# A change to a kernel

A Trainium2 kernel in raw Bass. Each change is traced through the code before it is run; then its result is given, and at the end why.

## The inputs

From the reference program:

~~~python
D_MODEL = 2048
BATCH = 1
SEQ = 256
DEPTH = 1
DEC_BATCH = 8
DEC_SEQ = 8
PAST_LEN = 2048
PAGE_SIZE = 128
CONV_W = D_MODEL // 4
NSA_W = D_MODEL // 2
MLSTM_W = D_MODEL // 4
MIX_W = CONV_W + NSA_W + MLSTM_W
CONV_K = 3
HEAD_DIM = 64
NSA_HEADS = NSA_W // HEAD_DIM
NSA_KV_HEADS = 4
NSA_GROUP = NSA_HEADS // NSA_KV_HEADS
CMP_STRIDE = 16
CMP_BLOCK = 2 * CMP_STRIDE
SEL_BLOCK = 64
SEL_TOPN = 16
WINDOW = 512
SEL_QBLOCK = 64
WIN_QBLOCK = 128
MLSTM_HEADS = 4
MLSTM_DH = MLSTM_W // MLSTM_HEADS
MLSTM_CHUNK = 64
PEER_HEADS = 8
PEER_NKEYS = 128
PEER_EXPERTS = PEER_NKEYS * PEER_NKEYS
PEER_DKEY = 256
PEER_TOPK = 16
PEER_TBLOCK = 128
RMS_EPS = 1e-6
MASK_BIG = 1e9
SPLIT_SIZES = (CONV_W, CONV_W, CONV_W, NSA_W, 6 * NSA_KV_HEADS * HEAD_DIM, 3 * NSA_HEADS,
               MLSTM_W, MLSTM_W, MLSTM_W, MLSTM_W, MLSTM_HEADS, MLSTM_HEADS)
IN_COLS = sum(SPLIT_SIZES)
kernel_name = 'hymba_conv_nsa_mlstm_peer_step'
~~~

The reference program's inputs, by name, type and shape:

~~~text
x_prompt: float32 [1, 256, 2048]
x_sample: float32 [8, 8, 2048]
cache_nsa_kv: float32 [1, 160, 128, 4, 4, 64]
state_win_kv: float32 [1, 8, 512, 2, 4, 64]
state_conv: float32 [1, 8, 2, 512]
state_mlstm_C: float32 [1, 8, 4, 128, 128]
state_mlstm_n: float32 [1, 8, 4, 128]
state_mlstm_m: float32 [1, 8, 4]
page_table: int32 [8, 16]
norm1_g: float32 [1, 2048]
w_in: float32 [1, 2048, 6200]
conv_w: float32 [1, 3, 512]
mlstm_gate_b: float32 [1, 2, 4]
mlstm_norm_g: float32 [1, 512]
w_out: float32 [1, 2048, 2048]
norm2_g: float32 [1, 2048]
peer_wq: float32 [1, 2048, 2048]
peer_subkeys: float32 [1, 8, 2, 128, 128]
peer_u: float32 [1, 16384, 2048]
peer_v: float32 [1, 16384, 2048]
final_norm_g: float32 [2048]
~~~

## The kernel

This version passes the check below. Parts that the changes do not touch are left out, as marked.

~~~python
from contextlib import ExitStack
import numpy as np
import concourse.bass as bass
from concourse import mybir
F32 = mybir.dt.float32
I32 = mybir.dt.int32
BF16 = mybir.dt.bfloat16
U32 = mybir.dt.uint32
ALU = mybir.AluOpType
ACT = mybir.ActivationFunctionType
AX = mybir.AxisListType.X
P = 128
D = 2048
SEQ, DEC_B, DEC_S = 256, 8, 8
# ... lines 15 to 19 left out
WIN = 512
# ... lines 21 to 33 left out
ZC = 6200
TILES = 3
ROWS = [128, 128, 64]
KT = D // P
# ... lines 38 to 41 left out
KS = KT // NSLOT
# ... lines 43 to 66 left out
    before = [slot[:p].count(b) for p, b in enumerate(slot)]
# ... lines 68 to 115 left out
def bc(ap, shape):
    return ap.to_broadcast(shape)
def hybrid_step(nc, at, ncol, const, x_prompt, x_sample, cache_nsa_kv, state_win_kv, state_conv, state_mlstm_C,
                state_mlstm_n, state_mlstm_m, page_table, norm1_g, w_in, conv_w, mlstm_gate_b, mlstm_norm_g,
                w_out, norm2_g, peer_wq, peer_subkeys, peer_u, peer_v, final_norm_g,
                y_prompt, y_sample, p_rows, p_win, p_conv, p_C, p_n, p_m,
                s_rows, s_win, s_conv, s_C, s_n, s_m,
                new_kv, conv_ext, branch_out, x1_rows, z_rows):
    with ExitStack() as ctx:
        def sem(name):
            return ctx.enter_context(nc.semaphore(name))
# ... lines 127 to 132 left out
        R_X = R_PROD + D // 2
        R_XT = R_X + D
        R_Y = R_XT + D
        R_SKT = R_Y + D
        R_RING = R_SKT + D
        R_Z = R_RING + NSLOT * KS * WC
# ... lines 139 to 147 left out
        X, XT, Y = mem(R_X, D), mem3(R_XT, KT, P), mem(R_Y, D)
        QP = mem3(R_Y, 16, P)
        RING = mem(R_RING, NSLOT * KS * WC).rearrange("p (s k n) -> p s k n", s=NSLOT, k=KS)
        TAILW = mem3(R_RING, KT, TAIL)
        Z = [mem(R_Z, ZC), mem(R_Z + ZC, ZC), mem(R_Z, ZC)]
        G2B = [z[:, 0:D] for z in Z]
        XS, XTS = mem(R_Z + ZC, D), mem3(R_X + 1024, KT, 64)
# ... lines 155 to 160 left out
        ACC = [mem(R_ACC, D), mem(R_Z + ZC, D), X]
# ... lines 162 to 218 left out
            return small(a * b).rearrange("p (a b) -> p a b", a=a)
        G1T, G2T, GB = small(KT), small(KT), small(8)
        ss, rstd = small(4), small(4)
        WAITED = small(1)
        GATE = small(48)
        PT_ROW = small(128).bitcast(I32)
        smx, ssum, srec = small(4), small(4), small(4)
        blk, blkw, blkb, top8 = small(33), small(33), small(33), small(8)
        pmx, psm, pfac = small3(2, 4), small3(2, 4), small3(2, 4)
        cmx, csm = small(16), small(16)
        ILOG, FLOG, BCUM, GLOG, MMAX, MT1, MT2, MLAST, MNEW, WL, SSQ, BM = (small3(TILES, MH) for _ in range(12))
        M0, M0B, DEN, EX, QN = small(MH), small(MH), small(2), small(2), small(8)
        DECD, DECB = small3(MH, DEC_B), small3(MH, DEC_B)
        NT, NO = small(32), small(36)
        EIDX, GG = small3(TILES, EXPERTS).bitcast(I32), small3(TILES, EXPERTS)
        DOTS = small(EXPERTS)
# ... lines 235 to 241 stand in the diff
        ld_xs, a_zs, st_z, ld_z = sem("sample_x_in"), sem("sample_z_staged"), sem("sample_z_stored"), sem("sample_z_in")
        st_kv, st_out = sem("new_kv_stored"), sem("outputs_stored")
        t_qk, v_qk = sem("qk_transposed"), sem("qkt_stored")
        pages_in, pv_in, win_in, vnew_in = sem("pages_in"), sem("page_values_in"), sem("window_in"), sem("new_values_in")
        v_qb, t_cmp, a_cmp, t_kt, a_kt = sem("qb_ready"), sem("cmp_kv_done"), sem("cmp_kv_stored"), sem("keys_transposed"), sem("keys_stored")
        t_wins, t_small, t_sel = sem("win_scores_done"), sem("cmp_new_scores_done"), sem("sel_scores_done")
        v_winm, v_cmpm, v_selm = sem("win_masked"), sem("cmp_max_ready"), sem("sel_masked")
        a_p, v_pc, t_imp = sem("sample_exp_done"), sem("cmp_probs_ready"), sem("importance_done")
        t_pt, a_pt, t_pv, v_or = sem("probs_transposed"), sem("probs_t_stored"), sem("values_done"), sem("branch_rows_ready")
        st_or, ld_os, a_gate = sem("branch_rows_stored"), sem("branch_rows_in"), sem("gate_exp_done")
        v_crep, t_pc, v_pck, t_pcs, v_pcm, a_pce = (sem("compress_repeated"), sem("pcmp_kv_done"), sem("pcmp_kv_stored"),
                                                    sem("pcmp_scores_done"), sem("pcmp_masked"), sem("pcmp_exp_done"))
        v_pcp, t_pct, v_pct, t_pcv, v_pcy = sem("pcmp_probs_ready"), sem("pcmp_transposed"), sem("pcmp_t_stored"), sem("pcmp_values_done"), sem("pcmp_y_ready")
        t_us, v_um, a_ue, t_ut, a_ut, t_uv, v_uy = (sem("unit_scores_done"), sem("unit_masked"), sem("unit_exp_done"),
                                                    sem("unit_transposed"), sem("unit_t_stored"), sem("unit_values_done"), sem("unit_y_ready"))
# ... lines 257 to 269 left out
        ld_g2, ld_gf, ld_sk, t_sk, v_sk, a_qp, t_sc, a_sc = (
            sem("norm2_g_in"), sem("final_g_in"), sem("subkeys_in"), sem("subkeys_transposed"), sem("subkeys_t_stored"),
            sem("peer_q_stored"), sem("key_scores_done"), sem("key_scores_stored"))
        v_cd, a_cd, v_route, v_acc0 = sem("candidates_shifted"), sem("gates_exp"), sem("routes_ready"), sem("peer_sum_starts")
# ... lines 274 to 286 left out
        rows = lambda t: slice(0, ROWS[t])
# ... lines 288 to 304 left out
        def sample_nsa(pe):
            ident, comp = k_("ident"), k_("compress")
            pe.sem_inc(t_pv, 7)
            with pe.Fori(0, DEC_B) as b:
# ... lines 309 to 352 left out
                def turn(n):
                    bank = 4 + n % 2
                    if n == 0:
                        last = nc.tensor.transpose(ps[:, bank, 0:128], PC, ident)
                    elif n == 1:
                        pe.wait_ge(a_p, b * 3 + 2)
                        for w in range(4):
                            last = nc.tensor.transpose(ps[:, bank, w * 128:w * 128 + 128], SW[:, w * 128:w * 128 + 128], ident)
                    elif n == 2:
                        pe.wait_ge(a_p, b * 3 + 3)
                        nc.tensor.transpose(ps[0:8, bank, 0:128], SW[:, 512:520], ident)
                        last = nc.tensor.transpose(ps[0:8, bank, 128:256], SS[:, 2048:2056], ident)
                    else:
                        for q in range(4):
                            o = (n - 3) * 512 + q * 128
                            last = nc.tensor.transpose(ps[:, bank, q * 128:q * 128 + 128], SS[:, o:o + 128], ident)
# ... lines 369 to 445 left out
                pe.wait_ge(a_ut, UT0[t] + (t + 1) * (n + 1))
                if n >= 2:
                    pe.wait_ge(v_uy, NU * t + n - 1)
                for g in range(GRP):
                    for kt in range(t + 1):
                        o = ZKV + 512 * br + 256 + kv * 64
                        last = nc.tensor.matmul(ps[:, 6 + n % 2, g * 64:g * 64 + 64], PPT[:, kt, g * P:g * P + P],
                                                Z[kt][:, o:o + 64], start=(kt == 0), stop=(kt == t))
                last.then_inc(t_uv, 1)
        @block.sync
        def _(sp):
            sp.dma_start(KONST, const).then_inc(ld_const, 16)
            sp.dma_start(GB, mlstm_gate_b.rearrange("a b h -> a (b h)").to_broadcast([P, 8])).then_inc(ld_small, 16)
            sp.dma_start(PT_ROW[0:1, :], page_table.rearrange("(a b) g -> a (b g)", a=1)).then_inc(ld_pt, 16)
            x_rows = [x_prompt[0, 0:P], x_prompt[0, P:SEQ], x_sample.rearrange("b s d -> (b s) d")]
            ext_rows = [conv_ext[0:258], conv_ext[0:258], conv_ext[258:338].rearrange("(b s) n -> b s n", s=10)]
            for t in range(TILES):
                r = rows(t)
                if t < 2:
                    if t:
                        sp.wait_ge(v_acc0, 1)
# ... lines 467 to 490 stand in the diff
                kv = Z[t][r, ZKV:ZKV + 1536]
                if t < 2:
                    q = slice(P * t, P * t + P)
                    sp.dma_start(p_rows[0, 0, q].rearrange("p a h d -> p (a h d)"), kv[:, 0:1024]).then_inc(st_out, 16)
                    sp.dma_start(p_win[0, 0, q].rearrange("p a h d -> p (a h d)"), kv[:, 1024:1536]).then_inc(st_out, 16)
                else:
                    sp.dma_start(new_kv, kv).then_inc(st_kv, 16)
                    sp.dma_start(s_rows[0].rearrange("b s a h d -> (b s) (a h d)"), kv[:, 0:1024]).then_inc(st_out, 16)
                    def pages(b, part, done, which=range(NPAGE)):
                        for g in which:
                            page = sp.value_load(PT_ROW[0:1, bass.ds(b * NPAGE + g, 1)], min_val=0, max_val=cache_nsa_kv.shape[1] - 1)
                            sp.dma_start(PAGES[g][:, part], cache_nsa_kv[0].rearrange("g p a h d -> g p (a h d)")[bass.ds(page, 1)]
                                         .rearrange("g p n -> (g p) n")[:, part]).then_inc(done, 16)
                    def window(b):
                        for w in range(4):
                            sp.dma_start(WINP[w], state_win_kv[0].rearrange("b (w p) a h d -> b w p (a h d)", p=P)[bass.ds(b, 1), w]
# ... lines 507 to 548 left out
                if t < 2:
                    sp.dma_start(ext[2 + P * t:2 + P * t + P], u).then_inc(st_u, 16)
                    sp.wait_ge(st_u, 32 + 16 * t)
                    if t == 1:
                        sp.dma_start(p_conv[0, 0], ext[256:258]).then_inc(st_out, 16)
                    for j, o in ((0, ZQ + 512), (1, CH)):
                        sp.dma_start(Z[t][:, o:o + 512], ext[P * t + j:P * t + j + P]).then_inc(ld_u, 16)
                else:
# ... lines 557 to 559 left out
                    sp.dma_start(s_conv[0], ext[:, 8:10]).then_inc(st_out, 16)
# ... lines 561 to 568 left out
                if t == 1:
# ... lines 570 to 573 left out
                    sp.dma_start(p_n[0, 0], N32[32:36]).then_inc(st_out, 16)
                    sp.dma_start(p_m[0], MNEW[0:1, 1]).then_inc(st_out, 16)
                if t == 2:
                    sp.wait_ge(st_or, 48 * DEC_B + 48)
                    for n in range(3):
                        sp.dma_start(OS[n][0:64], branch_out[n].rearrange("b q h d -> (b q) (h d)")).then_inc(ld_os, 16)
                    sp.dma_start(MC[3], state_mlstm_C[0].rearrange("b h d e -> h d b e")[3]).then_inc(ld_mc, 16)
                    out_weights(4, 12)
                    for h in range(MH):
                        sp.wait_ge(v_c, MH + h + 1)
                        sp.dma_start(s_C[0].rearrange("b h d e -> h d b e")[h], MC[h]).then_inc(st_c, 16)
                    sp.wait_ge(v_no, 2)
                    sp.dma_start(s_n[0].rearrange("b h d -> (b h) d"), N32[0:32]).then_inc(st_out, 16)
                    for b in range(DEC_B):
                        sp.dma_start(s_m[0, b:b + 1], MNEW[8 * b:8 * b + 1, 2]).then_inc(st_out, 16)
                sp.wait_ge(v_y, t + 1)
                if t == 2:
                    sp.wait_ge(st_c, 16 * 2 * MH)
                sp.dma_start(X[r], x_rows[t]).then_inc(ld_xr, 16)
                sp.dma_start(G2B[t], norm2_g.to_broadcast([P, D])).then_inc(ld_g2, 16)
                for w, n0 in ((w_out, 0), (peer_wq, 16)):
                    for n in range(12 if w is w_out else 0, 16):
                        sp.wait_ge(w_used, W1[t] + n0 + n - 3)
# ... lines 597 to 604 stand in the diff
                    sp.wait_ge(v_x1, 8)
                    sp.dma_start(x1_rows[0], X).then_inc(st_x1, 16)
            sp.wait_ge(st_c, 16 * 2 * MH)
            sp.dma_start(ACC[1], x1_rows[0]).then_inc(ld_x1, 16)
            sp.dma_start(GFB, final_norm_g.rearrange("(a n) -> a n", a=1).to_broadcast([P, D])).then_inc(ld_gf, 16)
            for t in range(TILES):
                sp.wait_ge(v_out, t + 1)
                out = y_prompt[0, P * t:P * t + P] if t < 2 else y_sample.rearrange("b s d -> (b s) d")
                sp.dma_start(out, ACC[t][rows(t)]).then_inc(st_out, 16)
            sp.wait_ge(st_out, 16 * 23)
        @block.tensor
        def _(pe):
            ident, ones, comp = k_("ident"), k_("ones"), k_("compress")
            pe.wait_ge(ld_const, 16)
            def transposed(t, src, done, bank=0):
                r = ROWS[t]
                for j in range(4):
                    for q in range(4):
                        k = 4 * j + q
                        last = nc.tensor.transpose(ps[:, bank + j, q * P:q * P + r], src[0:r, k * P:(k + 1) * P], ident[0:r, 0:r])
                    last.then_inc(done, 1)
            stepped = [0]
            def row_step(bank=0):
                x = stepped[0]
                p = ON_PE[x]
                pe.wait_ge(g_in[SLOT[p]], 16 * BEFORE[p] + 16)
                pe.wait_ge(a_diag, x + 1)
                for j in range(4):
                    last = nc.tensor.matmul(ps[:, bank + j, :], DIAG[:, x % NDIAG], BUF[SLOT[p]][:, j * WC:j * WC + WC],
                                            start=(x in PE_AT), stop=(x + 1 in PE_AT))
                last.then_inc(p_used, 1)
                stepped[0] += 1
# ... lines 637 to 651 stand in the diff
                            pe.wait_ge(a_z, 13 * t + i + 1)
                            if t:
                                pe.wait_ge(a_zs, i + 1)
                        elif t == 0:
                            banks = (2 + i % 2,)
                            pe.wait_ge(a_z, 4 + max(i - 1, Z_FIRST))
                        else:
                            banks = (2, 3)
                            pe.wait_ge(a_z, 13 + 4 + i)
                            pe.wait_ge(a_zs, 4 + i)
                        if i < NFULL:
                            pe.wait_ge(w_slot[s], 4 * W0[t] + 16 * i + 16)
                        else:
                            pe.wait_ge(w_tail, 16 * t + 16)
                        steps = range(KS * s, KS * s + KS) if i < NFULL else range(KT)
                        weights = lambda k: RING[:, s, k - KS * s, :] if i < NFULL else TAILW[:, k, :]
                        n = WC if i < NFULL else TAIL
                        for k in steps:
                            last = nc.tensor.matmul(ps[:, banks[0], 0:n], XT[:, k, :], weights(k), start=(k == 0), stop=(k == KT - 1))
                        for k in steps if t else ():
                            for x in range(2):
                                last = nc.tensor.matmul(ps[64 * x:64 * x + 64, banks[1], 0:n // 2], XTS[:, k, :], weights(k)[:, x * (n // 2):(x + 1) * (n // 2)],
                                                        start=(k == 0), stop=(k == KT - 1))
                        last.then_inc(w_used if i < NFULL else z_done, 1)
                    filled = [0]
                    def fill():
                        z_part(Z_FIRST + filled[0] // NSLOT, filled[0] % NSLOT)
                        filled[0] += 1
                    for i in range(Z_FIRST):
                        for s in range(NSLOT):
                            z_part(i, s)
# ... lines 683 to 688 stand in the diff
                    last = nc.tensor.transpose(ps[:, Q_BANKS[t][n // 4], (n % 4) * P:(n % 4) * P + r], z[0:r, o:o + P], ident[0:r, 0:r])
                    if n % 4 == 3:
                        last.then_inc(t_qk, 1)
                def mlstm_qk():
                    for n, o in ((0, ZMQ), (1, ZMK)):
                        for h in range(MH):
                            last = nc.tensor.transpose(ps[:, 6 + n, h * P:h * P + r], z[0:r, o + h * P:o + h * P + P], ident[0:r, 0:r])
                        last.then_inc(t_mt, 1)
                if t < 2:
                    fill()
                pe.wait_ge(v_qk, 9 * t + 9)
                if t == 2:
                    pe.wait_ge(v_flush, 1)
                    sample_nsa(pe)
                else:
                    prompt_nsa(pe, t, fill)
# ... lines 705 to 723 left out
                def out_part(n):
# ... lines 725 to 727 left out
                    for j in range(KS):
                        last = nc.tensor.matmul(ps[0:r, 4 + c, :], XT[:, KS * Y_ORDER[i] + j, 0:r], RING[:, c, j, :],
# ... lines 730 to 748 left out
                for h in range(MH):
                    hh = MH * t + h
                    vals = [Z[u][0:ROWS[u], ZMV + h * P:ZMV + h * P + P] for u in tiles]
# ... lines 752 to 829 left out
                def pair_scores(c):
                    pe.wait_ge(a_qp, 4 * t + c + 1)
                    if c >= 2:
                        pe.wait_ge(a_sc, 4 * t + c - 1)
# ... lines 834 to 836 left out
                def query_transposed(c):
                    pe.wait_ge(a_q2, c + 1)
                    if c >= 2:
                        pe.wait_ge(a_sc, 4 * t + c - 1)
# ... lines 841 to 843 left out
                if t == 2:
                    for c in range(4):
                        if c >= 2:
                            pe.wait_ge(a_q2, c - 1)
                        for s in range(NSLOT):
# ... lines 849 to 851 left out
                            for k in range(KS):
                                last = nc.tensor.matmul(ps[0:64, 4 + c % 2, :], XT[:, KS * s + k, 0:64], RING[:, s, k, :],
# ... lines 854 to 866 left out
                for c in range(4):
                    if c >= 2:
                        pe.wait_ge(a_qp, 4 * t + c - 1)
                    for s in range(NSLOT):
# ... lines 871 to 873 left out
                        for j in range(4):
                            for k in range(KS):
                                last = nc.tensor.matmul(ps[:, 4 + c % 2, j * P:j * P + r], RING[:, s, k, j * P:j * P + P], XT[:, KS * s + k, 0:r],
# ... lines 877 to 886 left out
        def _(act):
            act.sem_inc(a_z, 4)
            act.sem_inc(a_zs, 4)
            def gelu_exp(t):
                act.wait_ge(v_ge, t + 1)
                nc.scalar.activation(GE1[:, 0:COLS[t]], GE1[:, 0:COLS[t]], ACT.Exp, scale=-GELU_C).then_inc(a_ge, 1)
            def first_square(u):
                act.wait_ge(ld_x, 16 * u + 16) if u < 2 else act.wait_ge(ld_xs, 16)
                if u:
                    act.wait_ge(a_own, u + 1)
                nc.scalar.activation(XSQ[rows(u)], (X, X, XS)[u][rows(u)], ACT.Square, accum_out=ss[rows(u), N1[u]]).then_inc(a_own, 1)
            def first_root(u):
                act.wait_ge(v_rstd1, R1[u])
                nc.scalar.activation(rstd[rows(u), N1[u]], ss[rows(u), N1[u]], ACT.Sqrt).then_inc(a_own, 1)
            def first_scale(u):
                x = (X, X, XS)[u][rows(u)]
                act.wait_ge(v_rstd1, R2[u])
                nc.scalar.activation(x, x, ACT.Copy, scale=rstd[rows(u), N1[u]]).then_inc(a_xn, 1)
                act.wait_ge(a_xn, u + 1)
            diags = [0]
            def weight_diags(n):
                for x in range(diags[0], diags[0] + n):
# ... lines 909 to 911 left out
                    nc.scalar.activation(DIAG[:, x % NDIAG], k_("ident"), ACT.Copy, scale=GG[:, 0, c:c + 1]).then_inc(a_diag, 1)
                diags[0] += n
            for t in range(TILES):
                m, r, z = ROWS[t], rows(t), Z[t]
                if t == 0:
                    first_square(0)
                    first_root(0)
                    first_scale(0)
# ... lines 920 to 938 left out
                nc.scalar.activation(GATE[r], z[r, ZG:ZG + 48], ACT.Exp, scale=-1.0).then_inc(a_gate, 1)
                def out_gate():
                    nc.scalar.activation(z[r, ZMO:ZMO + 512], z[r, ZMO:ZMO + 512], ACT.Exp, scale=-1.0).then_inc(a_sig, 1)
                def mlstm_qk():
                    if t == 1:
                        act.wait_ge(st_z, 32 * 13)
                    for bank, out in ((6, MQT[:, :, 0:m]), (7, MKT[:, :, P * (t % 2):P * (t % 2) + m])):
                        act.wait_ge(t_mt, 2 * t + 1 + bank // 7)
                        nc.scalar.copy(out, ps[:, bank].rearrange("p (h n) -> p h n", h=MH)[:, :, 0:m]).then_inc(a_mt, 1)
                if t < 2:
                    act.wait_ge(v_pcm, t + 1)
                    nc.scalar.activation(PCM, PCM, ACT.Exp, scale=SCALE).then_inc(a_pce, 1)
                    z_out(Z_FIRST)
                    def unit_exp(n):
                        act.wait_ge(v_um, NU * t + n + 1)
                        for g in range(GRP):
                            row = PP[:, n % 2, g, 0:(t + 1) * P]
                            nc.scalar.activation(row, row, ACT.Exp, bias=pmx[:, n % 2, g:g + 1], scale=SCALE,
# ... lines 957 to 974 left out
                else:
                    out_gate()
                    with act.Fori(0, DEC_B // 2) as bb:
                        for x in range(2):
# ... lines 979 to 983 left out
                            def keys(g):
# ... lines 985 to 989 left out
                                bank = (4, 2)[g % 2]
                                nc.scalar.copy((KTG, PTB)[g % 2], ps[:, bank:bank + 2, :]).then_inc(a_kt, 1)
# ... lines 992 to 1003 left out
                            nc.scalar.activation(PC[:, 0:127], PC[:, 0:127], ACT.Exp, bias=smx[:, 0:1], scale=SCALE,
# ... lines 1005 to 1007 left out
                            nc.scalar.activation(SW, SW, ACT.Exp, bias=smx[:, 2:3], scale=SCALE, accum_out=ssum[:, 2:3]).then_inc(a_p, 1)
# ... lines 1009 to 1013 left out
                            nc.scalar.activation(SS, SS, ACT.Exp, bias=smx[:, 1:2], scale=SCALE, accum_out=ssum[:, 1:2]).then_inc(a_p, 1)
# ... lines 1015 to 1018 left out
                def yt_stored(i):
                    j = Y_ORDER[i]
                    act.wait_ge(t_y, 4 * t + i + 1)
                    nc.scalar.copy(XT[:, 4 * j:4 * j + 4, 0:m], ps[:, y_bank(t, i)].rearrange("p (q n) -> p q n", q=4)[:, :, 0:m]).then_inc(a_yt, 1)
# ... lines 1023 to 1026 left out
                nc.scalar.activation(MT2[r, t], MT2[r, t], ACT.Exp, scale=-1.0).then_inc(a_mf, 1)
# ... lines 1028 to 1042 left out
                    nc.scalar.activation(WL[:, 0:2], WL[:, 0:2], ACT.Exp).then_inc(a_wl, 1)
                if t == 2:
                    act.wait_ge(v_wl, 3)
                    nc.scalar.activation(WL[r, 2], WL[r, 2], ACT.Exp).then_inc(a_wl, 1)
                    nc.scalar.activation(MT1[r, 2], MT1[r, 2], ACT.Exp).then_inc(a_wl, 1)
                act.wait_ge(v_ssq, t + 1)
                nc.scalar.activation(SSQ[r, t], SSQ[r, t], ACT.Sqrt).then_inc(a_ssq, 1)
                for i in range(2, 4):
                    yt_stored(i)
                act.wait_ge(v_x1, 4 * t + 4)
                nc.scalar.activation(Y[r], X[r], ACT.Square, accum_out=ss[r, 1:2]).then_inc(a_ss2, 1)
                act.wait_ge(v_ss2, 2 * t + 1)
                nc.scalar.activation(rstd[r, 1:2], ss[r, 1:2], ACT.Sqrt).then_inc(a_ss2, 1)
                act.wait_ge(v_ss2, 2 * t + 2)
                nc.scalar.activation(H[t][r], X[r], ACT.Copy, scale=rstd[r, 1:2]).then_inc(a_h, 1)
                for k in range(KT):
# ... lines 1059 to 1064 stand in the diff
                        act.wait_ge(v_route, 4 * t + c - 1)
                    nc.scalar.copy(SC[c % 2][r], ps[r, 6 + c % 2].rearrange("p (q n) -> p q n", q=4)).then_inc(a_sc, 1)
                for c in range(4):
                    act.wait_ge(w_used, W1[t] + 16 + 4 * c + 4)
                    if t == 2:
                        if c >= 2:
                            act.wait_ge(t_q2, c - 1)
                        nc.scalar.copy(QTOK[0:64, c % 2], ps[0:64, 4 + c % 2, :]).then_inc(a_q2, 1)
                        act.wait_ge(t_q2, c + 1)
                    bank = 6 + c % 2 if t == 2 else 4 + c % 2
                    nc.scalar.copy(QP[:, 4 * c:4 * c + 4, 0:m], ps[:, bank].rearrange("p (j n) -> p j n", j=4)[:, :, 0:m]).then_inc(a_qp, 1)
                    if t and c < 3:
                        weight_diags(PE_PLAN[c + 1])
                    elif t:
                        weight_diags(NDIAG)
                    if t == 2:
# ... lines 1081 to 1099 stand in the diff
            for t in range(TILES):
                r = rows(t)
                act.wait_ge(v_x2, t + 1)
                nc.scalar.activation(JUNK[t % 2][r], ACC[t][r], ACT.Square, accum_out=ss[r, t:t + 1]).then_inc(a_ss3, 1)
                act.wait_ge(v_ss3, t + 1)
                nc.scalar.activation(rstd[r, t:t + 1], ss[r, t:t + 1], ACT.Sqrt).then_inc(a_ss3, 1)
        @block.vector
        def _(dve):
            cnt = Counts(dve)
            taken = [0]
            def own(ins, plain=False):
                cnt.own(ins, v_own)
                if plain:
                    nc.vector.memset(WAITED, 0.0)
            def take(n):
                for p in ON_DVE[taken[0]:taken[0] + n]:
# ... lines 1116 to 1118 left out
                    if kind == "u":
                        nc.vector.tensor_tensor_reduce(out=PROD, in0=rows_in, in1=H[t], scale=1.0, scalar=0.0, op0=ALU.mult,
# ... lines 1121 to 1144 left out
            def add_tensor_sums(group, bank):
                dve.wait_ge(p_used, PE_AT[group + 1])
                for j in range(4):
                    a = ACC[0][:, j * WC:j * WC + WC]
                    own(nc.vector.tensor_tensor(a, a, ps[:, bank + j], ALU.add))
# ... lines 1150 to 1160 left out
            def first_mean(u):
                dve.wait_ge(a_own, R1[u])
                nc.vector.tensor_scalar(ss[rows(u), N1[u]], ss[rows(u), N1[u]], 1.0 / D, EPS, ALU.mult, ALU.add).then_inc(v_rstd1, 1)
            def first_rstd(u):
                dve.wait_ge(a_own, R2[u])
                nc.vector.reciprocal(rstd[rows(u), N1[u]], rstd[rows(u), N1[u]]).then_inc(v_rstd1, 1)
            def besides_head(t, h):
                r, z = rows(t), Z[t]
# ... lines 1169 to 1198 left out
            def route_pair(t, c):
                m, r, sets, hs = ROWS[t], rows(t), slice(4 * c, 4 * c + 4), slice(2 * c, 2 * c + 2)
# ... lines 1201 to 1205 left out
                own(nc.vector.tensor_tensor(CAND[r].rearrange("p h (i j) -> p h i j", i=TOPK), bc(tv(0).unsqueeze(3), [m, 2, TOPK, TOPK]),
                                            bc(tv(1).unsqueeze(2), [m, 2, TOPK, TOPK]), ALU.add))
# ... lines 1208 to 1212 left out
                for x, rank, num in ((0, FHI, E1), (1, FLO, E2)):
                    oh, ohf = OH[r].rearrange("p (h k i) -> p h k i", h=2, k=TOPK), OH[r].rearrange("p (x i) -> p x i", i=TOPK)
                    own(nc.vector.tensor_tensor(ohf, bc(k_("iota16")[r].unsqueeze(1), [m, 32, TOPK]),
                                                bc(flat(rank).unsqueeze(2), [m, 32, TOPK]), ALU.is_equal))
                    own(nc.vector.tensor_tensor(oh, oh, bc(ti(x).unsqueeze(2), [m, 2, TOPK, TOPK]), ALU.mult))
                    own(nc.vector.reduce_sum(flat(num), ohf, AX))
                if t < 2:
                    nc.vector.scalar_tensor_tensor(out=EIDX[r, t, 32 * c:32 * c + 32], in0=flat(E1), scalar=float(NKEY), in1=flat(E2),
                                                   op0=ALU.mult, op1=ALU.add).then_inc(v_route, 1)
                else:
                    for odd in range(2):
                        o = (64 * odd + 16 * c, 64 * odd + 16 * c + 16)
                        own(nc.vector.scalar_tensor_tensor(out=EIDX[r, 2, o[0]:o[1]], in0=E1[r, 2 * c + odd], scalar=float(NKEY),
                                                           in1=E2[r, 2 * c + odd], op0=ALU.mult, op1=ALU.add))
                    nc.vector.tensor_copy(EIDX[64:P, 2, 16 * c:16 * c + 16], EIDX[r, 2, o[0]:o[1]]).then_inc(v_route, 1)
                dve.wait_ge(v_route, 4 * t + c + 1)
            dve.wait_ge(ld_const, 16)
            own(nc.vector.memset(NO, 0.0))
            for t in range(TILES):
                m, r, z = ROWS[t], rows(t), Z[t]
                if t == 0:
# ... lines 1234 to 1245 stand in the diff
                        dve.wait_ge(w_used, W0[1] + max(i - 2, 0))
                        take(3 if i % 3 else 2)
                    paced_at[0] += n
                paced(NSLOT * Z_FIRST)
                if t == 2:
                    dve.wait_ge(st_x1, 16)
                qt = QTS if t == 2 else QT
                for bank in range(2):
                    dve.wait_ge(t_qk, 3 * t + bank + 1)
                    for e in range(2):
                        for x in range(2):
                            nc.vector.tensor_copy(qt[64 * e:64 * e + 64, 4 * bank:4 * bank + 4].rearrange("p (m x) n -> p x m n", x=2)[:, x, :, 0:m],
                                                  ps[64 * x:64 * x + 64, Q_BANKS[t][bank]].rearrange("p (e m n) -> p e m n", e=2, m=2)[:, e, :, 0:m]
                                                  ).then_inc(v_qk, 1)
                dve.wait_ge(t_qk, 3 * t + 3)
                if t < 2:
# ... lines 1262 to 1279 left out
                if t < 2:
                    paced()
                    for u in range(t + 1):
                        nc.vector.tensor_copy(CREP[:, u].rearrange("p (h c) -> p h c", c=16),
                                              bc(k_("compress")[:, 120 - 8 * u:136 - 8 * u].unsqueeze(1), [P, 8, 16])).then_inc(v_crep, 1)
                    dve.wait_ge(t_pc, t + 1)
                    nc.vector.tensor_copy(KC.rearrange("p a b -> p (a b)"), ps[:, 5, 0:32]).then_inc(v_pck, 1)
                    for o in range(2):
                        for v in range(2):
                            nc.vector.tensor_tensor(VBD[:, o, 256 * v:256 * v + 256].rearrange("p (g d) -> p g d", g=GRP),
                                                    bc(ps[:, 6, (2 * o + v) * 64:(2 * o + v) * 64 + 64].unsqueeze(1), [P, GRP, HD]),
                                                    bc(k_("headmask")[:, 4 * v:4 * v + 4].unsqueeze(2), [P, GRP, HD]), ALU.mult).then_inc(v_pck, 1)
# ... lines 1292 to 1294 left out
                    for e in range(2):
                        own(nc.vector.tensor_tensor(PCM.rearrange("p (k e g c) -> p e k g c", e=2, k=2, g=GRP)[:, e],
                                                    ps[:, 0 if e else 7, 0:128].rearrange("p (k g c) -> p k g c", k=2, g=GRP),
                                                    bc(k_("cmpneg%d" % t).unsqueeze(1).unsqueeze(1), [P, 2, GRP, 16]), ALU.add))
                    own(nc.vector.reduce_max(cmx, s3, AX))
                    nc.vector.tensor_tensor(s3, s3, bc(cmx.unsqueeze(2), [P, HEADS, 16]), ALU.subtract).then_inc(v_pcm, 1)
                    paced()
                    dve.wait_ge(a_pce, t + 1)
                    nc.vector.tensor_tensor(s3, s3, bc(k_("cmpone%d" % t).unsqueeze(1), [P, HEADS, 16]), ALU.mult).then_inc(v_pcp, 1)
# ... lines 1304 to 1312 left out
                    for o in range(2):
                        dve.wait_ge(t_pcv, 2 * t + o + 1)
                        nc.vector.tensor_tensor(Y[:, YB + o * 512:YB + o * 512 + 512].rearrange("p (h d) -> p h d", d=HD),
                                                ps[:, 6 + o].rearrange("p (h d) -> p h d", d=HD),
                                                bc(csm[:, 8 * o:8 * o + 8].unsqueeze(2), [P, 8, HD]), ALU.mult).then_inc(v_pcy, 1)
                    def unit_mask(n):
# ... lines 1319 to 1324 left out
                        own(nc.vector.tensor_tensor(PP[:, n % 2, :, t * P:t * P + P], src[:, :, t * P:t * P + P],
                                                    bc(k_("causal").unsqueeze(1), [P, GRP, P]), ALU.add))
# ... lines 1327 to 1331 left out
                    for n, (br, kv) in enumerate(UNITS):
# ... lines 1333 to 1339 left out
                        own(nc.vector.tensor_tensor(OTMP.rearrange("p (g d) -> p g d", g=GRP),
                                                    ps[:, 6 + n % 2, 0:256].rearrange("p (g d) -> p g d", g=GRP),
                                                    bc(pfac[:, n % 2].unsqueeze(2), [P, GRP, HD]), ALU.mult))
# ... lines 1343 to 1350 left out
                else:
# ... lines 1352 to 1355 left out
                    for b in range(DEC_B):
# ... lines 1357 to 1387 left out
                        for g in range(4):
                            dve.wait_ge(t_sel, 4 * b + g + 1)
                            own(nc.vector.tensor_tensor(SS[:, g * 512:g * 512 + 512].rearrange("p (n k) -> p n k", k=64),
                                                        ps[:, g].rearrange("p (n k) -> p n k", k=64),
                                                        bc(blkb[:, 8 * g:8 * g + 8].unsqueeze(2), [P, 8, 64]), ALU.add))
# ... lines 1393 to 1422 left out
                for h in range(MH):
# ... lines 1424 to 1451 left out
                    if t == 2:
                        bm = k_("batchmask")
                        own(nc.vector.tensor_tensor(QCM[r], ps[r, m_memory:m_memory + 2, :].rearrange("p j (b e) -> p (j b) e", e=DH),
                                                    bc(bm[r].unsqueeze(2), [m, DEC_B, DH]), ALU.mult))
# ... lines 1456 to 1466 left out
                    own(nc.vector.tensor_tensor_reduce(out=HN[r], in0=yh, in1=yh, scale=1.0, scalar=0.0, op0=ALU.mult, op1=ALU.add,
# ... lines 1468 to 1471 left out
                    if t == 2 and h == 0:
                        dve.wait_ge(ld_os, 48)
                        for n in range(3):
                            o = OS[n][r].rearrange("p (h d) -> p h d", d=HD)
                            own(nc.vector.tensor_tensor(o, o, bc(gate[:, n].unsqueeze(2), [m, HEADS, HD]), ALU.mult))
# ... lines 1477 to 1485 left out
                if t == 1:
                    nc.vector.tensor_tensor(WL[:, 0:2], GLOG[:, 0:2], bc(MLAST[:, 1:2], [P, 2, MH]), ALU.subtract).then_inc(v_wl, 1)
# ... lines 1488 to 1496 left out
                for h in range(MH if t else 0):
# ... lines 1498 to 1508 left out
                    else:
                        nc.vector.tensor_scalar(KW[r, 0], z[r, ZMK + h * DH:ZMK + h * DH + DH], WL[r, 2, h:h + 1], DH ** -0.5, ALU.mult, ALU.mult)
                        nc.vector.tensor_tensor(VB[r], bc(z[r, ZMV + h * DH:ZMV + h * DH + DH].unsqueeze(1), [m, DEC_B, DH]),
                                                bc(k_("batchmask")[r].unsqueeze(2), [m, DEC_B, DH]), ALU.mult).then_inc(v_kw, 1)
                        dve.wait_ge(ld_mc, 16 * MH)
                        own(nc.vector.tensor_tensor(MC[h], MC[h], bc(DECB[:, h].unsqueeze(2), [P, DEC_B, DH]), ALU.mult))
# ... lines 1515 to 1531 left out
                own(nc.vector.tensor_tensor(y, y, bc(SSQ[r, t].unsqueeze(2), [m, MH, DH]), ALU.mult))
                dve.sem_inc(v_y, 1)
                dve.wait_ge(ld_xr, 16 * t + 16)
                for c in range(4):
                    if t:
                        take(5)
                    dve.wait_ge(w_used, W1[t] + 12 + c + 1)
                    x = X[r, c * WC:c * WC + WC]
                    nc.vector.tensor_tensor(x, x, ps[r, 4 + c, :], ALU.add).then_inc(v_x1, 1)
                if t == 0:
                    for j in range(4):
                        dve.wait_ge(t_sk, j + 1)
                        nc.vector.tensor_copy(SKT[:, 4 * j:4 * j + 4], ps[:, j].rearrange("p (q n) -> p q n", q=4)).then_inc(v_sk, 1)
                dve.wait_ge(a_ss2, 2 * t + 1)
                nc.vector.tensor_scalar(ss[r, 1:2], ss[r, 1:2], 1.0 / D, EPS, ALU.mult, ALU.add).then_inc(v_ss2, 1)
                dve.wait_ge(a_ss2, 2 * t + 2)
                nc.vector.reciprocal(rstd[r, 1:2], rstd[r, 1:2]).then_inc(v_ss2, 1)
                dve.wait_ge(t_h, 4 * t + 4)
                dve.wait_ge(ld_g2, 16 * t + 16)
                own(nc.vector.tensor_tensor(H[t][r], H[t][r], G2B[t][r], ALU.mult))
# ... lines 1552 to 1557 stand in the diff
                    if t:
                        take(10 if c == 0 else 0)
                    if t == 2 and c == 0:
# ... lines 1561 to 1572 stand in the diff
                own(nc.vector.reduce_sum(GSUM[r], g, AX))
                own(nc.vector.reciprocal(GSUM[r], GSUM[r]))
                if t < 2:
                    own(nc.vector.tensor_tensor(g, g, bc(GSUM[r].unsqueeze(2), [m, PH, TOPK]), ALU.mult))
                else:
                    own(nc.vector.tensor_tensor(CVAL[r], g, bc(GSUM[r].unsqueeze(2), [m, PH, TOPK]), ALU.mult))
                    for odd in range(2):
                        own(nc.vector.tensor_copy(GG[64 * odd:64 * odd + 64, 2, 0:64].rearrange("p (c k) -> p c k", k=TOPK),
                                                  CVAL[r].rearrange("p (c x) k -> p x c k", x=2)[:, odd]))
                    own(nc.vector.memset(X[64:P], 0.0))
            def final_norm(t):
                x2, c, r = ACC[t][rows(t)], slice(t, t + 1), rows(t)
                dve.wait_ge(a_ss3, 2 * t + 1)
                nc.vector.tensor_scalar(ss[r, c], ss[r, c], 1.0 / D, EPS, ALU.mult, ALU.add).then_inc(v_ss3, 1)
                if t < 2:
                    take(2)
# ... lines 1589 to 1605 left out
            own(nc.vector.tensor_copy(HALF[rows(2)], X[64:P]))
            nc.vector.tensor_tensor(X[rows(2)], X[rows(2)], HALF[rows(2)], ALU.add).then_inc(v_x2, 1)
            final_norm(2)
        @block.gpsimd
        def _(pool):
            tables = {"u": peer_u[0], "v": peer_v[0], "p": peer_v[0]}
            for p, (kind, t, c) in enumerate(ORDER):
# ... lines 1613 to 1615 left out
                if SLOT[p] >= NBUF and q is None:
                    pool.wait_ge(w_used, W1[2] + W_REST)
                if q is not None:
# ... lines 1619 to 1621 left out
_INS = ["x_prompt", "x_sample", "cache_nsa_kv", "state_win_kv", "state_conv", "state_mlstm_C", "state_mlstm_n",
        "state_mlstm_m", "page_table", "norm1_g", "w_in", "conv_w", "mlstm_gate_b", "mlstm_norm_g", "w_out", "norm2_g",
        "peer_wq", "peer_subkeys", "peer_u", "peer_v", "final_norm_g"]
_OUTS = [("y_prompt", (1, 256, 2048)), ("y_sample", (8, 8, 2048)), ("p_rows", (1, 1, 256, 4, 4, 64)),
         ("p_win", (1, 1, 256, 2, 4, 64)), ("p_conv", (1, 1, 2, 512)), ("p_C", (1, 1, 4, 128, 128)), ("p_n", (1, 1, 4, 128)),
         ("p_m", (1, 1, 4)), ("s_rows", (1, 8, 8, 4, 4, 64)), ("s_win", (1, 8, 512, 2, 4, 64)), ("s_conv", (1, 8, 2, 512)),
# ... lines 1628 to 1646 left out
~~~

## The check

Each version is built for the chip and then run in the instruction-level simulator with its race detector on. The run must end, and the outputs must be finite and agree with the reference within bounds. A version can fail by a data race, a semaphore race, a deadlock, NaN or inf, wrong values, a read of memory that it has not written, or a refusal by the build. The simulator fills memory that was never written with NaN and refuses most reads of bytes that still belong to an earlier tile.

## Change 1, to the kernel above

~~~diff
--- before.py
+++ after.py
@@ -235,7 +235,7 @@
         ps = ctx.enter_context(nc.psum_tensor("ps", [P, 8, 512], F32))
         ld_const, ld_x, ld_small, ld_pt = sem("ld_const"), sem("x_in"), sem("ld_small"), sem("ld_page_table")
         v_own, a_own, a_xn = sem("vector_step_done"), sem("x_ss_or_root"), sem("x_scaled")
-        v_rstd1, t_x, v_xt = sem("rstd1_ready"), sem("x_transposed"), sem("xt_stored")
+        v_rstd1, t_x, v_xt, a_xt = sem("rstd1_ready"), sem("x_transposed"), sem("xt_stored"), sem("second_xt_stored")
         w_slot = [sem("w_slot%d_in" % s) for s in range(NSLOT)]
         w_used, w_tail = sem("w_slot_used"), sem("w_tail_in")
         z_done, a_z = sem("z_product_done"), sem("z_stored")
@@ -467,24 +467,25 @@
                     sp.dma_start(X[r], x_rows[t]).then_inc(ld_x, 16)
                     if t:
                         sp.dma_start(XS[rows(2)], x_rows[2]).then_inc(ld_xs, 16)
-                        sp.wait_ge(v_cd, 1)
                     else:
                         with nc.allow_non_contiguous_dma(reason="vectors laid along partitions"):
                             sp.dma_start(G1T, norm1_g[0].rearrange("(k p) -> p k", p=P)).then_inc(ld_small, 16)
                             sp.dma_start(G2T, norm2_g[0].rearrange("(k p) -> p k", p=P)).then_inc(ld_small, 16)
                     for i in range(NFULL):
                         for s in range(NSLOT):
-                            if i:
+                            if t or i:
                                 sp.wait_ge(w_used, W0[t] + i * NSLOT + s - 3)
                             sp.dma_start(RING[:, s], w_part(w_in, Z_ORDER[i], s)).then_inc(w_slot[s], 16)
                     sp.wait_ge(w_used, W0[t] + 4 * NFULL - 3)
                     sp.dma_start(TAILW, w_in[0].rearrange("(k p) n -> p k n", p=P)[:, :, NFULL * WC:]).then_inc(w_tail, 16)
                     if t == 0:
                         sp.dma_start(SK, peer_subkeys[0].rearrange("h c n d -> n (h c) d")).then_inc(ld_sk, 16)
+                        sp.dma_start(s_win[0].rearrange("b w a h d -> b w (a h d)")[:, 0:WIN - 8],
+                                     state_win_kv[0].rearrange("b w a h d -> b w (a h d)")[:, 8:WIN]).then_inc(st_out, 16)
                     sp.wait_ge(a_z, 13 * t + 17)
                 else:
                     sp.wait_ge(v_c, MH)
-                    sp.wait_ge(st_out, 16 * 7)
+                    sp.wait_ge(st_out, 16 * 8)
                     sp.wait_ge(st_z, 32 * 13)
                     sp.dma_start(Z[2][r], z_rows).then_inc(ld_z, 16)
                     sp.wait_ge(ld_z, 16)
@@ -597,8 +598,6 @@
                         part = w_part(w, n % 4, Y_ORDER[n // 4]) if w is w_out else w_part(w, n // 4, n % 4)
                         sp.dma_start(RING[:, n % 4], part).then_inc(w_slot[n % 4], 16)
                 if t == 2:
-                    sp.dma_start(s_win[0].rearrange("b w a h d -> b w (a h d)")[:, 0:WIN - 8],
-                                 state_win_kv[0].rearrange("b w a h d -> b w (a h d)")[:, 8:WIN]).then_inc(st_out, 16)
                     sp.dma_start(s_win[0].rearrange("b w a h d -> b w (a h d)")[:, WIN - 8:WIN],
                                  new_kv.rearrange("(b s) n -> b s n", s=8)[:, :, 1024:1536]).then_inc(st_out, 16)
                 if t == 1:
@@ -637,15 +636,16 @@
             for t in range(TILES):
                 r = ROWS[t]
                 z = Z[t]
-                if t:
-                    pe.wait_ge(a_sc, 4 * t)
                 if t < 2:
                     pe.wait_ge(a_xn, t + 1)
                     transposed(t, X, t_x)
                     if t:
                         pe.wait_ge(a_xn, 3)
+                        pe.wait_ge(a_sc, 4)
                         transposed(2, XS, t_x, 4)
-                    pe.wait_ge(v_xt, (4, 12)[t])
+                        pe.wait_ge(a_xt, 32)
+                    else:
+                        pe.wait_ge(v_xt, 4)
                     def z_part(i, s):
                         if i < Z_FIRST:
                             banks = (4 + i % 4, i % 4)
@@ -683,6 +683,7 @@
                     fill()
                     pe.wait_ge(a_z, 13 * t + 4 + Z_FIRST)
                 else:
+                    pe.wait_ge(a_sc, 4 * t)
                     pe.wait_ge(ld_z, 16)
                 for n in range(12):
                     o = ZQ + P * n if n < 8 else ZKV + 512 * (1 + (n - 8) // 2) + P * (n % 2)
@@ -1059,6 +1060,13 @@
                     if k % 4 == 0:
                         act.wait_ge(t_h, 4 * t + k // 4 + 1)
                     nc.scalar.activation(XT[:, k, 0:m], ps[:, k // 4, (k % 4) * P:(k % 4) * P + m], ACT.Copy, scale=G2T[:, k:k + 1]).then_inc(a_ht, 1)
+                if t == 0:
+                    first_square(1)
+                    first_square(2)
+                    first_root(1)
+                    first_root(2)
+                    first_scale(1)
+                    first_scale(2)
                 def scores_out(c):
                     act.wait_ge(t_sc, 4 * t + c + 1)
                     if c >= 2:
@@ -1081,19 +1089,17 @@
                         scores_out(c)
                     elif c:
                         scores_out(c - 1)
-                    if t == 0 and c == 2:
-                        first_square(1)
-                        first_square(2)
-                if t == 0:
-                    first_root(1)
-                    first_root(2)
                 if t < 2:
                     scores_out(3)
                 if t:
                     weight_diags(PE_PLAN[4] - NDIAG)
                 if t == 0:
-                    first_scale(1)
-                    first_scale(2)
+                    for u, xt, bank in ((1, XT, 0), (2, XTS, 4)):
+                        n = ROWS[u]
+                        for k in range(KT):
+                            if k % 4 == 0:
+                                act.wait_ge(t_x, 4 * u + k // 4 + 1)
+                            nc.scalar.activation(xt[:, k, 0:n], ps[:, bank + k // 4, (k % 4) * P:(k % 4) * P + n], ACT.Copy, scale=G1T[:, k:k + 1]).then_inc(a_xt, 1)
                 act.wait_ge(v_cd, t + 1)
                 nc.scalar.activation(GG[r, t], GG[r, t], ACT.Exp).then_inc(a_cd, 1)
             gelu_exp(2)
@@ -1234,12 +1240,10 @@
                     first_mean(0)
                     first_rstd(0)
                     dve.wait_ge(ld_small, 48)
-                for u, xt, bank in ([(0, XT, 0)], [(1, XT, 0), (2, XTS, 4)], [])[t]:
-                    n = ROWS[u]
-                    for j in range(4):
-                        dve.wait_ge(t_x, 4 * u + j + 1)
-                        nc.vector.tensor_tensor(xt[:, 4 * j:4 * j + 4, 0:n], ps[:, bank + j].rearrange("p (q n) -> p q n", q=4)[:, :, 0:n],
-                                                bc(G1T[:, 4 * j:4 * j + 4].unsqueeze(2), [P, 4, n]), ALU.mult).then_inc(v_xt, 1)
+                for j in range(4 if t == 0 else 0):
+                    dve.wait_ge(t_x, j + 1)
+                    nc.vector.tensor_tensor(XT[:, 4 * j:4 * j + 4], ps[:, j].rearrange("p (q n) -> p q n", q=4),
+                                            bc(G1T[:, 4 * j:4 * j + 4].unsqueeze(2), [P, 4, P]), ALU.mult).then_inc(v_xt, 1)
                 paced_at = [0]
                 def paced(n=1):
                     for i in range(paced_at[0], paced_at[0] + n if t == 1 else 0):
@@ -1552,6 +1556,10 @@
                 if t == 0:
                     nc.vector.tensor_copy(ACC[0], X).then_inc(v_acc0, 1)
                     dve.wait_ge(v_acc0, 1)
+                    first_mean(1)
+                    first_mean(2)
+                    first_rstd(1)
+                    first_rstd(2)
                 if t == 2:
                     own(nc.vector.tensor_copy(H[2][64:P], H[2][r]))
                 for c in range(4):
@@ -1561,12 +1569,6 @@
                         dve.wait_ge(st_c, 16 * 2 * MH)
                     dve.wait_ge(a_sc, 4 * t + c + 1)
                     route_pair(t, c)
-                    if t == 0 and c == 1:
-                        first_mean(1)
-                        first_mean(2)
-                    if t == 0 and c == 2:
-                        first_rstd(1)
-                        first_rstd(2)
                 g = GG[r, t].rearrange("p (h k) -> p h k", h=PH)
                 nc.vector.tensor_tensor(g, CVAL[r], bc(CVAL[r, :, 0:1], [m, PH, TOPK]), ALU.subtract).then_inc(v_cd, 1)
                 dve.wait_ge(a_cd, t + 1)
~~~

### Trace

1. The diff, hunk by hunk.
 - Semaphores: adds `a_xt`.
 - SP, t = 1: drops `sp.wait_ge(v_cd, 1)`; the i = 0 loads into RING now wait on `w_used` when t is set.
 - SP, t = 0: the bulk `s_win` copy moves here from t = 2, and the t = 2 wait becomes `16 * 8`.
 - PE: `a_sc` at `4 * t` moves behind the X transposes (t = 1, banks 0-3) and ahead of the XS transposes (banks 4-7). For t = 2 it stands before `ld_z`. XT readiness at t = 1 becomes `a_xt` 32.
 - ACT, t = 0: `first_square`, `first_root` and `first_scale` for u = 1, 2 move from inside and after the query loop to before it. 32 scaled copies into XT and XTS are added.
 - DVE: the t = 1 XT/XTS products go; `first_mean` and `first_rstd` for u = 1, 2 move to after the ACC copy.

2. Do the ring loads lose protection with `v_cd`? For t = 1, i = 0, s = 0 the wait is `W0[1] - 3`. W0[1] counts all earlier slot uses, so the last four uses, of slots 0 to 3, are numbers W0[1]-3 to W0[1]. Slot s is thus free at W0[1]+s-3, which is exactly `W0[t] + i * NSLOT + s - 3`. The ring is covered.

3. The `s_win` copy. It touches rows 0 to WIN-9, and the other copy touches rows WIN-8 to WIN-1, so their DRAM bytes are disjoint. It adds 16 to `st_out` before t = 2, so 7 transfers become 8 and the wait for 128 still means that all of them have landed. The total of 23 is unchanged, as the copy only moved.

4. The XT/XTS copies. 16 copies for u = 1 and 16 for u = 2 make `a_xt` 32, which matches the PE wait. u = 1 waits on `t_x` 5 to 8 and u = 2 on 9 to 12; t = 0 gave 4, and both t = 1 `transposed` calls give 4 each. Each copy takes one scale column `G1T[:, k:k + 1]`, a [P, 1] operand, from PSUM to SBUF, which is legal on ScalarE. XTS overlays X from column 1024. Its first write waits on `t_x` 9, after every transpose of X has finished, since the Trainium skill's tensor engine page states that matmuls complete in program order.

5. PSUM banks at t = 1. X is transposed into banks 0-3 while the scores of t = 0 sit in banks 6 and 7 (`ps[r, 6 + c % 2]`). XS goes into banks 4-7 only after `a_sc` 4. The t = 0 readers of banks 0-3, the `a_ht` copies, stand before `first_scale(1)` on ACT, and `a_xn` 2 gates the transposes. No overlap is found here.

6. Count order of the norm semaphores. On ACT `a_own` goes 1, 2 for u = 0, then 3, 4 for the squares and 5, 6 for the roots. On DVE `v_rstd1` takes the means and then the reciprocals in the same order as before. The values of R1 and R2 are left out, but the sequence has not changed.

7. Now the new position of `first_square(1)`. Its first line for u = 1 is `act.wait_ge(ld_x, 16 * u + 16)`, that is, `ld_x` 32. Which instruction raises it from 16 to 32? It is `sp.dma_start(X[r], x_rows[t]).then_inc(ld_x, 16)` at t = 1, behind `sp.wait_ge(v_acc0, 1)`. Both stand on the SP stream after everything SP does for t = 0.

8. What must SP finish in t = 0 first? Its last loop loads w_out and peer_wq, each load behind `sp.wait_ge(w_used, W1[t] + n0 + n - 3)`. For peer_wq n0 = 16 and n runs 0 to 15:
 - n = 0: W1 + 13.
 - n = 11: W1 + 24.
 - n = 12: W1 + 25.
 - n = 15: W1 + 28.
 
 w_out accounts for 16 uses. Each query group c accounts for four, as ACT's `act.wait_ge(w_used, W1[t] + 16 + 4 * c + 4)` confirms. W1 + 24 is therefore the end of c = 0 and c = 1, and W1 + 25 needs the first slot of c = 2.

9. What gates c = 2 on PE? The query loop has `if c >= 2: pe.wait_ge(a_qp, 4 * t + c - 1)`, so at t = 0, c = 2 needs `a_qp` 1. The QP buffer it hands over from is `ps[:, 4 + c % 2]`, so the wait cannot be met by an earlier group. `a_qp` rises only at `nc.scalar.copy(QP[:, 4 * c:4 * c + 4, 0:m], ...).then_inc(a_qp, 1)`, in ACT's query loop. Could it start above zero? The printed pre-increments on ACT are `a_z` and `a_zs`, and `pair_scores` waits for `4 * t + c + 1`, which fits a start at 0.

10. ACT's query loop now stands after `first_square(1)`. The cycle closes: ACT waits for `ld_x` 32; SP cannot reach that DMA because it is held at n = 12 on `w_used` W1 + 25; PE cannot deliver that use because it waits for `a_qp` 1; ACT would give `a_qp` 1 only after `first_square(1)`.

11. Is there a way round it? `v_acc0` does not help, since SP has not reached that wait. Four ring slots let SP run ahead by only four parts: n = 8 to 11 are issued when c = 1 drains, and 12 is refused. No other printed line raises `ld_x`. In the old order `first_square(1)` ran at c == 2, after ACT had waited for W1 + 28, which is just what n = 15 needs, so SP was free to reach the X load. The move takes that slack away.

12. The rest of the program then stalls behind these three. DVE passes the ACC copy and stops in `first_mean(1)`, which waits on `a_own` from the square that ACT never issues. DVE thus joins the wait and does not break it.

13. Weighing. Steps 2 to 6 close on their counts and orders. XSQ's address is left out, but nothing rests on it, as no schedule gets that far. The cycle of ACT, SP and PE depends on no timing: each wait has one printed producer and each producer stands behind another of the waits. The forecast is that the run stops in t = 0's query projection, with ACT, SP and PE waiting on one another.

Verdict before the run: it deadlocks (chance of passing: 3 in 100).

### Result

The version deadlocked.

~~~text
DeadlockException: Deadlock detected!
simulate(): machine quiescent with 33 timeline(s) still parked — deadlock:
  core 0 I-10756: parked on SemWait { wait: SyncWait { sync_type: semaphore, id: 231, ant_name: Some("routes_ready"), wait_mode: sem_ge_imm, wait_value: Some(1), wait_reg: None }, receive_overhead_ns: 8 }
  core 0 I-222: parked on SemWait { wait: SyncWait { sync_type: semaphore, id: 115, ant_name: Some("w_slot_used"), wait_mode: sem_ge_imm, wait_value: Some(73), wait_reg: None }, receive_overhead_ns: 0 }
  core 0 I-2616: parked on SemWait { wait: SyncWait { sync_type: semaphore, id: 226, ant_name: Some("peer_q_stored"), wait_mode: sem_ge_imm, wait_value: Some(1), wait_reg: None }, receive_overhead_ns: 29 }
  core 0 I-5365: parked on SemWait { wait: SyncWait { sync_type: semaphore, id: 101, ant_name: Some("x_in"), wait_mode: sem_ge_imm, wait_value: Some(32), wait_reg: None }, receive_overhead_ns: 4 }
  core 0 I-6440: parked on SemWait { wait: SyncWait { sync_type: semaphore, id: 105, ant_name: Some("x_ss_or_root"), wait_mode: sem_ge_imm, wait_value: Some(3), wait_reg: None }, receive_overhead_ns: 7 }
[cut]
~~~

## Trying a fix

Step 10 found this cycle: `w_slot_used` 73 is SP at n = 12 (W1 likely 48), `peer_q_stored` 1 is PE, `x_in` 32 is ACT. `x_ss_or_root` 3 is DVE, step 12. The rest is cut. The ACT norm block must follow the query copies that free SP, yet precede `scores_out(2)`.

~~~diff
--- before.py
+++ after.py
@@ -1061,11 +1061,4 @@
                         act.wait_ge(t_h, 4 * t + k // 4 + 1)
                     nc.scalar.activation(XT[:, k, 0:m], ps[:, k // 4, (k % 4) * P:(k % 4) * P + m], ACT.Copy, scale=G2T[:, k:k + 1]).then_inc(a_ht, 1)
-                if t == 0:
-                    first_square(1)
-                    first_square(2)
-                    first_root(1)
-                    first_root(2)
-                    first_scale(1)
-                    first_scale(2)
                 def scores_out(c):
                     act.wait_ge(t_sc, 4 * t + c + 1)
@@ -1090,4 +1083,11 @@
                     elif c:
                         scores_out(c - 1)
+                    if t == 0 and c == 2:
+                        first_square(1)
+                        first_square(2)
+                        first_root(1)
+                        first_root(2)
+                        first_scale(1)
+                        first_scale(2)
                 if t < 2:
                     scores_out(3)
~~~

At c == 2 ACT has seen W1 + 28, so SP's last peer_wq load and the X load can issue. DVE still runs its norm steps before `route_pair`; roots left after the loop would block `scores_out(2)`, which needs `v_route` 1, so all six calls stand at c == 2. Counts keep their order. The main risk is a hidden race from the dropped `v_cd` wait or a left-out buffer address; a pass is likelier than not. Chance of passing: 77 in 100.

The patched version passed the check.

The run confirms that the cycle is gone and shows no second fault; it was not run on a chip. The patch cures it, giving up squares ahead of the query loop. `route_pair(0, 0)` on DVE now waits for the roots at c == 2. "The ACT norm block must" precede `scores_out(2)` is false for `first_scale`: DVE's norm steps need only squares and roots. "The rest is cut" passes over a wait that is printed, `routes_ready` 1. `route_pair(0, 0)` raises it, behind `first_mean(1)` on DVE; ACT and DVE are parked elsewhere, so what waits there is on a line left out. Dropping `v_cd` was not tested alone.

## Why change 1 failed

The rule comes from the code: each engine's waits run in order, so no wait may depend on work that stands behind it. Before the change, the place of `first_square(1)` in ACT's query loop protected the X load, because ACT had already stored the query groups that SP's weight loads depend on. A chip would hang too, not run; the Trainium skill's page on debugging hangs lists unsatisfiable semaphore waits as a cause.

The trace in hindsight. The trace's forecast was right, by the right cause. Steps 7, 8 and 10 decided it.

Step 9, "the wait cannot be met by an earlier group", is false: at c = 2 the value 4·0 + 2 - 1 = 1 is met by group 0's copy. The cycle stands because that copy follows the squares on ACT.

Step 13, "each wait has one printed producer", is false for `w_used`: the query loop's increment is left out, inferred from ACT's wait. The try's claim that SP is free at W1 + 28 rests on that increment too. Step 5's "readers of banks 0-3, the `a_ht` copies" misses the DVE copies into SKT, which read `ps[:, j]`.

The failing run settles step 12's stop in `first_mean(1)`. The patched version passed with the changes of steps 2 to 6 in place, though none was tested alone.

To carry over. When work on one engine is moved earlier, find what raises each semaphore it waits on, a DMA or another engine's instruction, and check that the engine which issues it can get there without needing anything the moved work now holds back.
